# A change to a kernel

A Trainium2 kernel in raw Bass. Each change is traced through the code before it is run; then its result is given, and at the end why.

## The inputs

From the reference program:

~~~python
D_MODEL = 1024
BATCH = 1
SEQ = 256
DEPTH = 2
CTX_LEN = 256
GRID_W = 64
HEAD_DIM = 64
N_HEADS = 8
N_KV_HEADS = 2
GQA = N_HEADS // N_KV_HEADS
ATTN_WIDTH = N_HEADS * HEAD_DIM
KV_WIDTH = N_KV_HEADS * HEAD_DIM
WINDOW = 128
ATTN_BLOCK = 128
ATTN_SCALE = HEAD_DIM ** -0.5
ROPE_BASE = 10000.0
CONV_WIDTH = D_MODEL // 4
GM_WIDTH = D_MODEL // 4
GM_GROUPS = 4
GM_HEAD = GM_WIDTH // GM_GROUPS
CHUNK = 128
MIX_WIDTH = ATTN_WIDTH + CONV_WIDTH + GM_WIDTH
IN_WIDTH = ATTN_WIDTH + 2 * KV_WIDTH + 3 * CONV_WIDTH + 2 * GM_WIDTH
SPLIT_POINTS = (ATTN_WIDTH,
                ATTN_WIDTH + KV_WIDTH,
                ATTN_WIDTH + 2 * KV_WIDTH,
                ATTN_WIDTH + 2 * KV_WIDTH + CONV_WIDTH,
                ATTN_WIDTH + 2 * KV_WIDTH + 2 * CONV_WIDTH,
                ATTN_WIDTH + 2 * KV_WIDTH + 3 * CONV_WIDTH,
                ATTN_WIDTH + 2 * KV_WIDTH + 3 * CONV_WIDTH + GM_WIDTH)
N_GROUPS = 4
EXP_PER_GROUP = 8
TOP_K = 2
MOE_BLOCK = 128
def setup_inputs(seed=0):
    out = dict(first_inputs(seed))
    for name, value in second_inputs(seed + 1).items():
        if name != "x":
            out[name + "_2"] = value
    return out
def setup_inputs(seed=0):
    import zlib
    import numpy as np
    out = dict(_drawn_inputs(seed))
    spreads = {}
    factors = {'attn_sink': 8.0,
     'gm_bs': 5.396,
     'b_rg': 6.98,
     'b_re': 3.906,
     'swa_sinks_2': 8.0,
     'ssm_norm_w_2': 3.565,
     'norm_xq_w_2': 8.0,
     'norm_mem_w_2': 8.0}
    for name, (base, spread) in spreads.items():
        noise = np.random.default_rng([zlib.crc32(name.encode()), seed]).standard_normal(out[name].shape)
        drawn = base * np.exp(spread * noise) if base else spread * noise
        out[name] = __import__('jax').numpy.asarray(drawn.astype(out[name].dtype))
    for name, factor in factors.items():
        out[name] = (out[name] * factor).astype(out[name].dtype)
    return out
~~~

## The kernel

This version passes the check below. Parts that the changes do not touch are left out, as marked.

~~~python
from collections import defaultdict
from contextlib import ExitStack
import numpy as np
import concourse.bass as bass
from concourse import mybir
F32 = mybir.dt.float32
I32 = mybir.dt.int32
ALU = mybir.AluOpType
ACT = mybir.ActivationFunctionType
AX = mybir.AxisListType.X
P = 128
D = 1024
DC = D // P
DEPTH = 2
# ... lines 15 to 17 left out
E = 32
NG, EPG = 4, 8
# ... lines 20 to 23 left out
RING = 4
TILE = DC * 512
UNROLL = 4
OVERFLOW = tuple((2 * n - 1) // (P + 1) for n in (4 * P, 2 * P))
SLOT_BLOCKS = (8, 4)
XS_W = SLOT_BLOCKS[0] * P + P
NO_ROW = 4096
ADA_TILES = 12
IN2_TILES, OUT2_TILES, MEM_TILES = 12, 4, 5
STREAM = ("x0", "qb", "kb", "vb", "x1", "x2", "ga", "gb", "z0", "z1")
# ... lines 34 to 83 left out
def program(nc, d, ctx):
    def sb(name, shape, dt=F32):
        return ctx.enter_context(nc.sbuf_tensor(name, shape, dt))
    def sem(name):
        return ctx.enter_context(nc.semaphore(name))
    cst = sb("cst", [P, CONST_W])
    ring = sb("ring", [P, RING, DC, 512])
    S = sb("S", [P, 4, D])
# ... lines 92 to 94 left out
    lnB = sb("lnB", [P, 2, D])
# ... lines 96 to 100 left out
    wide = sb("wide", [P, E], I32)
# ... lines 102 to 106 left out
    ps = ctx.enter_context(nc.psum_tensor("ps", [P, 8, 512], F32))
    def const(name, w=P, off=0):
        return cst[:, _C[name] + off:_C[name] + off + w]
    ident = const("ident")
    iota = const("iota")
    class Carve:
        def __init__(self, start=0):
            self.at = start
        def __call__(self, *shape):
            n = int(np.prod(shape))
            v = scr[:, self.at:self.at + n]
            self.at += n
            assert self.at <= SCR, self.at
            if len(shape) == 2:
                v = v.rearrange("p (a b) -> p a b", a=shape[0])
            if len(shape) == 3:
                v = v.rearrange("p (a b c) -> p a b c", a=shape[0], b=shape[1])
            return v
    hT8 = hT[:, :].rearrange("p (c t) -> p c t", c=DC)
    hT16 = hT[:, :].rearrange("p (c t) -> p c t", c=16)
    xs_lo = hT[:, 0:3 * XS_W].rearrange("p (c t) -> p c t", c=3)
    cv = Carve()
# ... lines 129 to 132 left out
    cv = Carve(attn_end)
# ... lines 134 to 142 left out
    lnS = Carve(cv.at - 2056)(2, D)
    cv = Carve()
    xgT = cv(2, DC, 128)
    eb = cv(2, 512)
    gbuf = cv(2, 512)
    gT = cv(2, 4, 128)
    ysb = cv(2, D)
    xs_hi = cv(5, XS_W)
    wr = cv(DC, 36)
    rb = cv(36)
    mst = cv(ADA_TILES, P)
    cv = Carve()
    lg = cv(4, 36)
# ... lines 156 to 162 stand in the diff
    R = cv(2, 512).rearrange("p k (t e) -> p k t e", t=4)
    ov3 = cv(8, 32)
    ov4 = cv(8, 32)
    assert cv.at <= 3072, cv.at
    cv = Carve(3072)
    oh = cv(2, 4 * 32).rearrange("p k (t e) -> p k t e", t=4)
    t32 = cv(2, 4 * 32).rearrange("p k (t e) -> p k t e", t=4)
    rk = cv(160)
# ... lines 171 to 180 stand in the diff
    bo40 = cv(2, 4 * 40).rearrange("p k (t e) -> p k t e", t=4)
    u40 = cv(2, 4 * 40).rearrange("p k (t e) -> p k t e", t=4)
    un = cv(2, 4 * 32).rearrange("p k (t e) -> p k t e", t=4)
    tabf = cv(40)
    assert cv.at <= 7168, cv.at
    cv = Carve(8192)
    yg = [cv(2, D), cv(2, D)]
    cv = Carve(attn_end)
# ... lines 189 to 199 left out
    cv = Carve(attn_end)
# ... lines 201 to 212 left out
    memV = hb[:, 0:2, :].rearrange("p a (c t) -> p (a c) t", c=4)
# ... lines 214 to 235 left out
    mx = col(2)
# ... lines 237 to 243 left out
    rt = [col(4) for _ in range(12)]
    g4 = [col(16).rearrange("p (t g) -> p t g", t=4) for _ in range(3)]
# ... lines 246 to 266 left out
    memT_d = nc.dram_tensor("memT_scratch", (DEPTH, P, 2048), F32, kind="Internal").ap()
# ... lines 268 to 271 left out
    ring_full = [sem(f"ring_full{i}") for i in range(RING)]
    acc_full, acc_free = sem("acc_full"), sem("acc_free")
    av_full, av_free = sem("av_full"), sem("av_free")
    mem_rows, mem_norm, mem_out, mem_in = sem("mem_rows"), sem("mem_norm"), sem("mem_out"), sem("mem_in")
    kv_out = sem("kv_out")
# ... lines 277 to 288 left out
    ln1_in, ln2_in = sem("ln1_in"), sem("ln2_in")
    cols_ready, modc_ready = sem("cols_ready"), sem("modc_ready")
    mixed_out = sem("mixed_out")
    plan_ready, dest_ready = sem("plan_ready"), sem("dest_ready")
# ... lines 293 to 311 left out
    rows_T = sem("rows_T")
    xs_act, xs_dve = sem("xs_act"), sem("xs_dve")
    m_xc = sem("m_xc")
    m_h1, m_h3 = sem("m_h1"), sem("m_h3")
    m_e = sem("m_e")
    m_g = sem("m_g")
    m_gt, m_ge = sem("m_gt"), sem("m_ge")
    m_y, m_ye = sem("m_y"), sem("m_ye")
    m_yw = [sem("m_yw0"), sem("m_yw1")]
    tab_in, tab_out = sem("tab_in"), sem("tab_out")
    ov = [{n: sem(f"ov{l}_{n}") for n in ("w1_in", "w3_in", "w2_in", "rows_T", "h13",
# ... lines 323 to 329 left out
    def scb(n):
        return ps[:, 6 + n % 2, :]
# ... lines 332 to 345 left out
    blocks_before = [0, E]
    slot_blocks_before = [0, SLOT_BLOCKS[0]]
    released = {}
    for l in range(DEPTH):
# ... lines 350 to 355 stand in the diff
        return 16 * (6 * DEPTH + 7 * (l + 1))
    def rows_of(l):
        return 2 if l < DEPTH - 1 else 1
    def loads(l, n):
        return 16 * n * sum(rows_of(k) for k in range(l + 1))
    def memory_tile(g):
        flat = ring[:, g % RING, :, :].rearrange("p c n -> p (c n)")
# ... lines 363 to 366 left out
    def _(pe):
        T = defaultdict(int)
        mm = nc.tensor.matmul
# ... lines 370 to 389 left out
        def tile(g):
            pe.wait_ge(ring_full[g % RING], 16 * (g // RING + 1))
# ... lines 392 to 434 left out
        def gqa_score(qT, kT, lo, hi):
            def score(n, h):
                bank = sc_bank()
                o = HD * (h % 2)
                mm(bank[:, 0:hi(n) - lo(n)], qT[o:o + HD, h // 2, n * P:(n + 1) * P],
                   kT[o:o + HD, h // GQA, lo(n):hi(n)], start=True, stop=True).then_inc(sc_full, 1)
            return score
        for l in range(DEPTH):
# ... lines 443 to 490 left out
            if l == 0:
# ... lines 492 to 500 left out
                for t in range(nt):
                    queries(t)
                    if t == 0:
                        pe.wait_ge(mem_norm, 1)
                        nc.tensor.transpose(tp_bank()[:, 0:80], nmem_rows,
                                            ident[0:80, 0:80]).then_inc(tp_full, 1)
# ... lines 507 to 626 left out
            pe.wait_ge(mem_in, 16 * (2 * l + 1))
# ... lines 628 to 633 left out
            mm(bank[:, 0:E], const("ustrict"), chosen[:, 0:E], start=True, stop=True)
            for u in range(nt):
                mm(bank[:, (u + 1) * E:(nt + 1) * E], const("ones"), chosen[:, 0:(nt - u) * E], start=(u == 0),
                   stop=False)
            last = mm(bank[:, E:nt * E], const("ustrict"), chosen[:, E:nt * E], start=False, stop=True)
# ... lines 639 to 642 left out
            nb = SLOT_BLOCKS[0]
            for k in range(2):
                for t in range(nt):
                    last = mm(bank[:, 0:nb], R[:, k, t, :], bo[:, k, t, 0:nb],
                              start=(k == 0 and t == 0), stop=(k == 1 and t == nt - 1))
            last.then_inc(acc_full, 1)
            memory_keys(8 * DC - T["keys"])
            B0, G0 = blocks_before[l], baseM[l]
            pe.wait_ge(acc_free, T["acc"])
            pe.wait_ge(av_free, T["av"])
# ... lines 653 to 680 stand in the diff
                    for q in range(2 if not is_wide or cols > 512 else 1):
                        if not is_wide:
                            out = ps[64 * q:64 * q + 64, bank,
                                     0 if cols > 512 else half * q:half if cols > 512 else half * (q + 1)]
                            last = mm(out, lhs(c)[:, 0:64], w(c)[:, half * q:half * (q + 1)],
                                      start=(c == 0), stop=(c == n - 1))
                        elif cols > 512:
                            last = mm(ps[:, bank + q, :], lhs(c), w(c)[:, half * q:half * (q + 1)],
                                      start=(c == 0), stop=(c == n - 1))
                        else:
# ... lines 691 to 735 stand in the diff
            pe.wait_ge(dest_ready, l + 1)
            n_over = pe.value_load(ovid[0:1, 8:9], min_val=0, max_val=8)
            with pe.If(n_over > 0):
                with pe.Fori(0, OVERFLOW[l]) as j:
                    pe.wait_ge(o["rows_T"], j + 1)
                    pe.wait_ge(o["w1_in"], j * 16 + 16)
                    for c in range(DC):
                        mm(ps[:, 0, :], xgT[:, 0, c, :], ring[:, slots[0], c, :], start=(c == 0), stop=(c == DC - 1))
                    pe.wait_ge(o["w3_in"], j * 16 + 16)
                    for c in range(DC):
                        last = mm(ps[:, 2, :], xgT[:, 0, c, :], ring[:, slots[1], c, :], start=(c == 0),
                                  stop=(c == DC - 1))
                    last.then_inc(o["h13"], 1)
                    pe.wait_ge(o["gated"], j + 1)
                    for c in range(4):
                        last = nc.tensor.transpose(ps[:, 0, c * P:(c + 1) * P], gbuf[:, 0, c * P:(c + 1) * P], ident)
# ... lines 752 to 754 left out
                    w = ring[:, slots[2], :, :].rearrange("p (k n) x -> p k (n x)", n=2)
# ... lines 756 to 762 left out
            pe.wait_ge(mem_in, 16 * (2 * l + 2))
# ... lines 764 to 774 left out
        for l in range(DEPTH):
# ... lines 776 to 823 left out
            def running_sums():
                need("v", v_ready)
                bank = acc_bank()
                for t in range(NX):
                    mm(bank[:, 16 * t:16 * t + 16], const("uincl"), dta[:, t, :], start=True, stop=True)
                    mm(bank[:, 32 + 16 * t:48 + 16 * t], const("ones"), dta[:, t, :], start=True, stop=True)
                mm(bank[:, 64:72], const("uincl"), spf[:, 0, 0:8], start=True, stop=True)
                mm(bank[:, 72:80], const("ones"), spf[:, 0, 0:8], start=True, stop=False)
                mm(bank[:, 72:80], const("uincl"), spf[:, 1, 0:8], start=False, stop=True).then_inc(acc_full, 1)
            def fill_and_sums(i):
                if i == 8:
                    running_sums()
                if i == 12:
                    pe.wait_ge(sums_ready, l + 1)
                    nc.tensor.transpose(tp_bank()[0:80, 0:P], cs, ident).then_inc(tp_full, 1)
# ... lines 839 to 887 left out
            def carried(q):
                bank = acc_bank()
                mm(bank, xc[:, 10 + q, P:2 * P], stT[:, q, :], start=True, stop=True).then_inc(acc_full, 1)
# ... lines 891 to 971 left out
    def _(sp_):
# ... lines 973 to 978 left out
        def dense(src, n, g):
            for i in range(n):
                dst = slot(g + i)
                sp_.dma_start(dst, src(i)).then_inc(ring_full[(g + i) % RING], 16)
        for l in range(DEPTH):
# ... lines 984 to 987 left out
            if l == 0:
# ... lines 989 to 993 left out
                sp_.dma_start(lnB[:, :, :], d["mem_2"].rearrange("(t p) n -> p t n", p=P)).then_inc(mem_rows, 16)
# ... lines 995 to 1005 left out
            G0, B0 = baseM[l], blocks_before[l]
            dense(lambda i: d["moe"][l][i], 3 * UNROLL, G0)
            with sp_.Fori(0, E // UNROLL - 1) as i:
                for j in range(3 * UNROLL):
                    q = j - RING
                    s = (m_h1, m_h3, m_y)[q % 3]
                    sp_.wait_ge(s, i * UNROLL + (B0 + UNROLL + q // 3 + 1))
                    sp_.dma_start(ring[:, (G0 + j) % RING, :, :].rearrange("p c n -> p (c n)"),
                                  d["moe"][l][i * (3 * UNROLL) + (3 * UNROLL + j)]).then_inc(ring_full[(G0 + j) % RING], 16)
            o = ov[l]
            sp_.wait_ge(dest_ready, l + 1)
            n_over = sp_.value_load(ovid[0:1, 8:9], min_val=0, max_val=8)
            with sp_.If(n_over > 0):
                sp_.wait_ge(m_y, B0 + E)
# ... lines 1020 to 1028 left out
        for l in range(DEPTH):
# ... lines 1030 to 1033 left out
            sp_.wait_ge(kv_out, 16 * 2 * DEPTH)
            sp_.dma_start(dst, kv_d[l]).then_inc(ring_full[at % RING], 16)
# ... lines 1036 to 1041 left out
    def _(pool):
        T = defaultdict(int)
        def load(dst, src, s):
            pool.dma_start(dst, src).then_inc(s, 16)
# ... lines 1046 to 1056 left out
        for l in range(DEPTH):
# ... lines 1058 to 1080 left out
            def to_all(dst, k, r, s):
                load(dst, mod_d[l, r:r + 1, k * D:(k + 1) * D].to_broadcast([P, D]), s)
            rows_to_memory(GATE_ROWS)
            for r in range(nr):
                to_all(lnB[:, r, :] if l == 0 else modB[:, 2, :], 2, r, gate_in)
# ... lines 1086 to 1090 left out
            if l == 0:
                bias_rows(1, slice(4, ADA_TILES))
            pool.wait_ge(mixed_out, l + 1)
            load(lnS[:, 0, :], d["ln1_g"][l:l + 1, :].to_broadcast([P, D]), ln1_in)
            load(lnS[:, 1, :], d["ln1_b"][l:l + 1, :].to_broadcast([P, D]), ln1_in)
            load(memT.rearrange("p c t -> p (c t)"), memT_d[l], mem_in)
            for t in range(nt):
                T["h2"] += 1
                pool.wait_ge(tok_ready, T["h2"])
                pool.dma_start(tok_d[t * P:(t + 1) * P, :], hb[:, t, :]).then_inc(tok_out, 16)
                T["to"] += 16
# ... lines 1102 to 1120 stand in the diff
                                        y[:, h * 512:(h + 1) * 512], None, bounds_check=4 * nt * P - 1,
                                        oob_is_err=False).then_inc(s, 16)
            pool.wait_ge(dest_ready, l + 1)
            for b in range(E):
# ... lines 1125 to 1130 stand in the diff
            n_over = pool.value_load(ovid[0:1, 8:9], min_val=0, max_val=8)
            with pool.If(n_over > 0):
                for j in range(OVERFLOW[l]):
                    pool.wait_ge(o["y_copied"], j + 1)
                    for h in range(2):
                        rows_to_tokens(E + j, ysb[:, 0, :], h, o["y_out"])
                    pool.wait_ge(o["y_out"], 32 * (j + 1))
            pool.wait_ge(m_xc, B0 + l + E + 1)
# ... lines 1139 to 1144 left out
        def mixer_params(l):
            load(snk, d["swa_sinks_2"][l:l + 1, :].to_broadcast([P, NH]), par_in)
            load(bfd[:, 0:8], d["b_forget_2"][l:l + 1, :].to_broadcast([P, 8]), par_in)
            load(bfd[:, 8:24], d["dt_bias_2"][l:l + 1, :].to_broadcast([P, 16]), par_in)
            load(aneg, d["a_log_2"][l:l + 1, :].to_broadcast([P, 16]), par_in)
            load(dskip, d["d_skip_2"][l:l + 1, :].to_broadcast([P, 16]), par_in)
# ... lines 1151 to 1167 left out
    def _(act):
        T = defaultdict(int)
        A = nc.scalar.activation
        def copy_turned(out, n, scale=None):
# ... lines 1172 to 1174 left out
            A(out, src, ACT.Copy, scale=1.0 if scale is None else scale).then_inc(tp_free, 1)
# ... lines 1176 to 1197 left out
        for l in range(DEPTH):
            nt = 4 if l < DEPTH - 1 else NX
            if l == 0:
                act.wait_ge(c_in, 16)
                A(ce, cact[:, :, :], ACT.Exp, scale=-1.0).then_inc(c_exp, 1)
# ... lines 1203 to 1217 left out
            if l == 0:
# ... lines 1219 to 1230 left out
                for k in range(DEPTH):
                    act.dma_start(memT_d[k], modB[:, 2 * k:2 * k + 2, :].rearrange("p a b -> p (a b)")).then_inc(mem_out, 16)
# ... lines 1233 to 1249 left out
            def memory_out(dst):
                act.wait_ge(sc_full, T["sc"] + 1)
                A(dst, scb(T["sc"]), ACT.Copy).then_inc(sc_free, 1)
                T["sc"] += 1
            def keys_out(k):
                memory_out(keys_new[:, k * 512:(k + 1) * 512])
# ... lines 1256 to 1263 left out
            for_dve(lambda: A(g4[0][:, 0:nt, :], g4[0][:, 0:nt, :], ACT.Exp))
            for_dve(lambda: A(rt[4][:, 0:nt], rt[4][:, 0:nt], ACT.Exp))
            keys_out(2)
            keys_out(3)
# ... lines 1268 to 1295 stand in the diff
            n_over = act.value_load(ovid[0:1, 8:9], min_val=0, max_val=8)
            with act.If(n_over > 0):
                with act.Fori(0, OVERFLOW[l]) as j:
                    expert_tokens(0, bass.ds(j + E, 1), o["rows_T"])
                    act.wait_ge(o["h13"], j + 1)
                    A(eb[:, 0, :], ps[:, 0, :], ACT.Silu).then_inc(o["silu"], 1)
                    act.wait_ge(o["gated_turned"], j + 1)
                    A(gT[:, 0, :, :], ps[:, 0, :].rearrange("p (c x) -> p c x", c=4),
                      ACT.Copy).then_inc(o["gated_T"], 1)
            def values_out(k):
                memory_out(values[:, (k % 2) * D + k // 2 * 512:(k % 2) * D + k // 2 * 512 + 512])
# ... lines 1307 to 1313 left out
            act.dma_start(kv_d[l][:, 2048:4096], values).then_inc(kv_out, 16)
# ... lines 1315 to 1329 left out
        def weighted_stream(t, k, n, l):
            for c in (0, 4):
                weighted(0, c, t, k, l)
            A(squares, S[:, t, :], ACT.Square, accum_out=nrm[:, n, t:t + 1]).then_inc(act_to_dve, 1)
            root(n, t)
        def sums_to_memory(l):
            T["tp"] += 1
            act.wait_ge(tp_full, T["tp"])
            A(sum_rows, tpb(T["tp"] - 1)[0:80, 0:P], ACT.Copy).then_inc(tp_free, 1)
# ... lines 1339 to 1351 left out
        for l in range(DEPTH):
# ... lines 1353 to 1366 left out
            A(esk, esk, ACT.Copy).then_inc(act_to_dve, 1)
# ... lines 1368 to 1388 left out
    def _(dve):
        T = defaultdict(int)
        V = nc.vector
        def step(ins):
            T["dve"] += 1
            ins.then_inc(dve_step, 1)
            dve.wait_ge(dve_step, T["dve"])
        def go(ins):
            T["dve"] += 1
            ins.then_inc(dve_step, 1)
        def done():
# ... lines 1400 to 1404 left out
        def tt(out, a, b, op):
            return V.tensor_tensor(out, a, b, op)
        def ts(out, a, s1, s2, op0, op1=None):
            if op1 is None:
                return V.tensor_scalar(out, a, s1, None, op0)
            return V.tensor_scalar(out, a, s1, s2, op0, op1)
        def stt(out, a, s, b, op0, op1):
            return V.scalar_tensor_tensor(out=out, in0=a, scalar=s, in1=b, op0=op0, op1=op1)
# ... lines 1413 to 1418 left out
        def by_act(ins=None):
            if ins is None:
                ins = V.tensor_copy(mx[:, 1:2], mx[:, 0:1])
            ins.then_inc(dve_to_act, 1)
            T["a2d"] += 1
            dve.wait_ge(act_to_dve, T["a2d"])
# ... lines 1425 to 1512 left out
        def ask(ins):
            ins.then_inc(dve_to_act, 1)
            T["a2d"] += 1
        def answer():
            dve.wait_ge(act_to_dve, T["a2d"])
# ... lines 1518 to 1548 left out
        for l in range(DEPTH):
# ... lines 1550 to 1630 left out
            else:
# ... lines 1632 to 1639 left out
                dve.wait_ge(kv_out, 16 * 2)
# ... lines 1641 to 1710 left out
            def beside_last(i):
# ... lines 1712 to 1730 left out
                if i == 3:
                    dve.wait_ge(ln2_in, 32)
# ... lines 1733 to 1782 left out
            def bc(v, n):
                return v[:, 0:nt].unsqueeze(2).to_broadcast([P, nt, n])
            def io(n):
                return iota[:, 0:n].unsqueeze(1).to_broadcast([P, nt, n])
            def first_max(out, val, m, tmp, tmp1, n):
                step(V.tensor_reduce(m[:, 0:nt], val, AX, ALU.max))
                step(tt(tmp, val, bc(m, n), ALU.is_equal))
                step(stt(tmp, tmp, -64.0, io(n), ALU.mult, ALU.add))
                step(V.tensor_reduce(tmp1[:, 0:nt], tmp, AX, ALU.min))
                step(tt(out, tmp, bc(tmp1, n), ALU.is_equal))
            gl = lg[:, 0:nt, 0:4]
            ohg = g4[1][:, 0:nt, :]
            first_max(ohg, gl, rt[0], g4[2][:, 0:nt, :], rt[1], NG)
            step(ts(g4[2][:, 0:nt, :], ohg, 1e30, -1e30, ALU.mult, ALU.add))
            for t in range(nt):
                go(tt(em[:, t, :].rearrange("p (g e) -> p g e", g=NG),
                      lg[:, t, 4:36].rearrange("p (g e) -> p g e", g=NG),
                      g4[2][:, t, :].unsqueeze(2).to_broadcast([P, NG, EPG]), ALU.add))
            done()
            emv, ta = em[:, 0:nt, :], t32[:, 0, 0:nt, :]
            oh1, oh2 = oh[:, 0, 0:nt, :], oh[:, 1, 0:nt, :]
            first_max(oh1, emv, rt[2], ta, rt[1], E)
            step(stt(emv, oh1, -2e30, emv, ALU.mult, ALU.add))
# ... lines 1806 to 1830 stand in the diff
                return v.unsqueeze(3).to_broadcast([P, 2, nt, n])
            def io2(n):
                return iota[:, 0:n].unsqueeze(1).unsqueeze(1).to_broadcast([P, 2, nt, n])
            r, q, e, x, w_, at, row = (v[:, :, 0:nt] for v in rp[0:7])
            step(tt(tav, both(rs[:, 0:nt, :]), ohv, ALU.mult))
# ... lines 1836 to 1838 left out
            step(tt(gev, per_row(w_, 9), io2(9), ALU.is_ge))
            step(tt(bov, gev[:, :, :, 0:8], gev[:, :, :, 1:9], ALU.subtract))
            step(V.tensor_reduce(row, gev[:, :, :, 1:9], AX, ALU.add))
            step(stt(row, row, -float(P), at, ALU.mult, ALU.add))
            step(tt(R[:, :, 0:nt, :], io2(P), per_row(row, P), ALU.is_equal))
            tell(tt(bov, bov, both(const("tokid", nt).unsqueeze(2).to_broadcast([P, nt, 8])), ALU.mult), v_ready)
            nb = SLOT_BLOCKS[0]
# ... lines 1846 to 1857 stand in the diff
                step(V.reciprocal(rt[6][:, 0:nt], rt[6][:, 0:nt]))
                step(tt(gates[:, 0, 0:nt], rt[6][:, 0:nt], rt[5][:, 0:nt], ALU.mult))
                step(tt(gates[:, 1, 0:nt], gates[:, 0, 0:nt], rt[4][:, 0:nt], ALU.mult))
            def overflow_plan():
                step(ts(nov, cnt, float(P + 1), None, ALU.is_ge))
                for m in (2, 3):
# ... lines 1864 to 1872 stand in the diff
                step(tt(ov4, upto.unsqueeze(1).to_broadcast([P, no, E]), jb, ALU.is_gt))
                step(tt(ov3, ov3, ov4, ALU.mult))
                step(tt(ov4, ov3, ovs.unsqueeze(1).to_broadcast([P, no, E]), ALU.mult))
                step(V.tensor_reduce(ov1, ov4, AX, ALU.add))
                step(stt(ov1, iota[:, 0:no], float(P), ov1, ALU.mult, ALU.add))
                step(ts(ov1, ov1, float(P), float(SLOT_BLOCKS[l] * P), ALU.add, ALU.min))
                step(V.tensor_copy(starts[:, E:E + no], ov1))
                step(tt(ov3, ov3, iota[:, 0:E].unsqueeze(1).to_broadcast([P, no, E]), ALU.mult))
                step(V.tensor_reduce(ov1, ov3, AX, ALU.add))
                step(V.tensor_copy(ovid[:, 0:8], ov1))
                step(V.tensor_copy(ovid[:, 8:9], upto[:, E - 1:E]))
            def of_expert(out, table):
                step(tt(tav, both(table), ohv, ALU.mult))
                step(V.tensor_reduce(out, tav, AX, ALU.add))
            bov40, u40v, unv, R0v = (v[:, :, 0:nt, :] for v in (bo40, u40, un, R0))
            def table_part(k):
                if k == 0:
                    of_expert(r, rkv)
                    step(ts(q, r, float(P), None, ALU.is_ge))
                    step(ts(w_, q, -1.0, 1.0, ALU.mult, ALU.add))
                if k == 1:
                    step(tt(bov40[:, :, :, 0:E], ohv, per_row(w_, E), ALU.mult))
                    for m in (2, 3):
                        step(ts(w_, r, float(m * P), None, ALU.is_ge))
                        step(tt(q, q, w_, ALU.add))
                if k == 2:
                    of_expert(x, ovx.unsqueeze(1).to_broadcast([P, nt, E]))
                if k == 3:
                    step(stt(r, q, -float(P), r, ALU.mult, ALU.add))
                    step(tt(x, x, q, ALU.add))
                    step(ts(q, q, 1.0, None, ALU.min))
                    step(tt(x, x, q, ALU.mult))
                    step(tt(bov40[:, :, :, E:E + 8], per_row(x, 8),
                            iota[:, 1:9].unsqueeze(1).unsqueeze(1).to_broadcast([P, 2, nt, 8]), ALU.is_equal))
                if k == 4:
                    for j in range(2):
                        step(ts(e[:, j, :], const("tokid", nt), 4.0, float(2 * j - NO_ROW), ALU.mult, ALU.add))
                    step(tt(u40v, bov40, per_row(e, E + 8), ALU.mult))
                if k == 5:
                    step(tt(unv, u40v[:, :, :, 0:E], bov40[:, :, :, 0:E], ALU.add))
                    step(tt(unv, unv, nar.unsqueeze(1).unsqueeze(1).to_broadcast([P, 2, nt, E]), ALU.mult))
                if k == 6:
# ... lines 1915 to 1921 stand in the diff
                tell(V.tensor_copy(ytab[:, 1, :], tabf), dest_ready)
            B0, K0 = blocks_before[l], slot_blocks_before[l]
# ... lines 1924 to 1955 stand in the diff
                dve.wait_ge(m_yw[p], 32 * ((B0 + E) // 2) + 16)
            with dve.If(n_over > 0):
                with dve.Fori(0, OVERFLOW[l]) as j:
                    dve.wait_ge(o["silu"], j + 1)
                    tt(gbuf[:, 0, :], ps[:, 2, :], eb[:, 0, :], ALU.mult).then_inc(o["gated"], 1)
                    dve.wait_ge(o["y"], j + 1)
                    V.tensor_copy(ysb[:, 0, :].rearrange("p (n x) -> p n x", n=2),
                                  ps[:, 6:8, :]).then_inc(o["y_copied"], 1)
                    dve.wait_ge(o["y_out"], j * 32 + 32)
            dve.wait_ge(last_in, loads(l, 1))
            for t in range(2):
                combine(l, t)
                if l == DEPTH - 1:
                    dve.wait_ge(ln2_in, 32 * DEPTH)
                    tell(affine(t, lnB[:, 0, :], lnB[:, 1, :]), h_ready)
            if l == DEPTH - 1:
                tell(V.tensor_copy(mx[:, 1:2], mx[:, 0:1]), phase)
                dve.wait_ge(kv_out, 16 * 2 * DEPTH)
        for l in range(DEPTH):
# ... lines 1975 to 1982 left out
            def take(k):
                bank, what, part = acc_job(), STREAM[k // 2], k % 2
# ... lines 1985 to 2257 left out
~~~

## The check

Each version is built for the chip and then run in the instruction-level simulator with its race detector on. The run must end, and the outputs must be finite and agree with the reference within bounds. A version can fail by a data race, a semaphore race, a deadlock, NaN or inf, wrong values, a read of memory that it has not written, or a refusal by the build. The simulator fills memory that was never written with NaN and refuses most reads of bytes that still belong to an earlier tile.

## Change 1, to the kernel above

~~~diff
--- before.py
+++ after.py
@@ -156,7 +156,7 @@
     em = cv(4, 32)
     mem_ = cv(4, 32)
     rs = cv(4, 32)
-    sums = [cv(64), cv(64)]
+    sums = [cv(2, 64), cv(2, 64)]
     ovs = cv(32)
     ge = cv(2, 36).rearrange("p k (t e) -> p k t e", t=4)
     bo = cv(2, 32).rearrange("p k (t e) -> p k t e", t=4)
@@ -171,10 +171,13 @@
     nov = cv(32)
     wid = cv(32)
     ovx = cv(32)
-    startf = cv(32)
+    pr = cv(2, E)
+    first = cv(2, E)
+    ovb = cv(32)
+    moved = cv(32)
     nar = cv(32)
     assert cv.at <= 4096, cv.at
-    keys_new = Carve(4096)(2048)
+    keys_new = lnB[:, :, :].rearrange("p a b -> p (a b)")
     memT = Carve(8192)(DC, 256)
     cv = Carve(5120)
     R0 = cv(2, 512).rearrange("p k (t e) -> p k t e", t=4)
@@ -350,6 +353,11 @@
         for b in range(E):
             for k, s in enumerate((m_h1, m_h3, m_y)):
                 released[baseM[l] + 3 * b + k] = (s, blocks_before[l] + b + 1)
+    def blocks_beside(l, u):
+        return range(1, 2) if u == 0 else range(2 * u, min(2 * u + 2, SLOT_BLOCKS[l]))
+    def block_banks(k):
+        u = k // 2
+        return (4, 5) if k < 2 or k % 2 == 0 else ((1, 3), (2, 0))[u % 2]
     def par_a(l):
         return 16 * 6 * (l + 1)
     def par_b(l):
@@ -653,28 +661,29 @@
             pe.wait_ge(tp_free, T["tp"])
             pe.wait_ge(sc_free, T["sc"])
             K0 = slot_blocks_before[l]
-            for k in range(SLOT_BLOCKS[l]):
+            def turn_block(k):
                 pe.wait_ge(rows_in[k % 4], 16 * (K0 // 4 + k // 4 + 1))
-                if k >= 2:
-                    pe.wait_ge(xs_act, K0 + k - 1)
-                    pe.wait_ge(xs_dve, 2 * (K0 + k - 1))
-                for j in range(3):
-                    for i in range(3 if j < 2 else 2):
-                        c = 3 * j + i
-                        last = nc.tensor.transpose(ps[:, 4 * (k % 2) + j, i * P:(i + 1) * P],
+                for j, bank in enumerate(block_banks(k)):
+                    for i in range(4):
+                        c = 4 * j + i
+                        last = nc.tensor.transpose(ps[:, bank, i * P:(i + 1) * P],
                                                    hb[:, k % 4, c * P:(c + 1) * P], ident)
                     last.then_inc(rows_T, 1)
-            pe.wait_ge(xs_act, K0 + SLOT_BLOCKS[l])
-            pe.wait_ge(xs_dve, 2 * (K0 + SLOT_BLOCKS[l]))
-            pe.wait_ge(tab_in, l + 1)
-            table = ps[:, 5, :]
-            pairs = [(k, t) for k in range(2) for t in range(nt)]
-            mm(table[:, 0:E + 8], R0[:, 0, 0, :], u40[:, 0, 0, :], start=True, stop=False)
-            for k, t in pairs:
-                mm(table[64:P, 0:E], R0[:, k, t, 0:64], un[:, k, t, :], start=False, stop=False)
-            for k, t in pairs[1:]:
-                last = mm(table[:, 0:E + 8], R0[:, k, t, :], u40[:, k, t, :], start=False, stop=(k, t) == pairs[-1])
-            last.then_inc(tab_out, 1)
+            def blocks_taken(n):
+                pe.wait_ge(xs_act, K0 + n)
+                pe.wait_ge(xs_dve, K0 + n)
+            def output_table():
+                pe.wait_ge(tab_in, l + 1)
+                table = ps[:, 3, :]
+                pairs = [(k, t) for k in range(2) for t in range(nt)]
+                mm(table[:, 0:E + 8], R0[:, 0, 0, :], u40[:, 0, 0, :], start=True, stop=False)
+                for k, t in pairs:
+                    mm(table[64:P, 0:E], R0[:, k, t, 0:64], un[:, k, t, :], start=False, stop=False)
+                for k, t in pairs[1:]:
+                    last = mm(table[:, 0:E + 8], R0[:, k, t, :], u40[:, k, t, :], start=False,
+                              stop=(k, t) == pairs[-1])
+                last.then_inc(tab_out, 1)
+            turn_block(0)
             def products(bank, w, n, cols, lhs, is_wide):
                 half = cols // 2
                 for c in range(n):
@@ -691,45 +700,60 @@
                             last = mm(ps[:, bank, :], lhs(c), w(c), start=(c == 0), stop=(c == n - 1))
                 return last
             pe.wait_ge(plan_ready, l + 1)
-            with pe.Fori(0, E // UNROLL) as i:
+            def expert(u, i, peeled):
+                p = u % 2
+                def moe_tile(k):
+                    q = G0 + 3 * u + k
+                    pe.wait_ge(ring_full[q % RING], i * 48 + 16 * (q // RING + 1))
+                    return ring[:, q % RING, :, :]
+                b = i * UNROLL + (B0 + u)
+                if peeled and u > 0:
+                    pe.wait_ge(dest_ready, l + 1)
+                    blocks_taken(blocks_beside(l, u - 1).stop if blocks_beside(l, u - 1) else SLOT_BLOCKS[l])
+                pe.wait_ge(m_xc, i * UNROLL + (B0 + l + u + 1))
+                w = (moe_tile(0), moe_tile(1))
+                is_wide = pe.value_load(wide[0:1, bass.ds(i * UNROLL + u, 1)], min_val=0, max_val=1)
+                def up(flag):
+                    for k, (bank, done) in enumerate(((p, m_h1), (2 + p, m_h3))):
+                        products(bank, lambda c: w[k][:, c, :], DC, 512, lambda c: xgT[:, p, c, :],
+                                 flag).then_inc(done, 1)
+                with pe.If(is_wide > 0):
+                    up(True)
+                with pe.Else():
+                    up(False)
+                if peeled:
+                    for k in blocks_beside(l, u):
+                        if k < 2 or k % 2 == 0:
+                            blocks_taken(k)
+                        turn_block(k)
+                    if u == 0:
+                        output_table()
+                pe.wait_ge(m_g, b + 1)
+                w2_ = moe_tile(2).rearrange("p (k n) x -> p k (n x)", n=2)
+                def down(flag):
+                    for c in range(4):
+                        bank, o = p + 2 * (c // 2), (c % 2) * P
+                        if flag:
+                            last = nc.tensor.transpose(ps[:, bank, o:o + P],
+                                                       gbuf[:, p, c * P:(c + 1) * P], ident)
+                        else:
+                            r = slice(64 * (c // 2), 64 * (c // 2) + 64)
+                            last = nc.tensor.transpose(ps[:, bank, o:o + 64],
+                                                       gbuf[r, p, c * P:(c + 1) * P], ident[r, r])
+                    last.then_inc(m_gt, 1)
+                    pe.wait_ge(m_ge, b + 1)
+                    products(6, lambda c: w2_[:, c, :], 4, D, lambda c: gT[:, p, c, :],
+                             flag).then_inc(m_y, 1)
+                with pe.If(is_wide > 0):
+                    down(True)
+                with pe.Else():
+                    down(False)
+            for u in range(UNROLL):
+                expert(u, 0, True)
+            blocks_taken(SLOT_BLOCKS[l])
+            with pe.Fori(1, E // UNROLL) as i:
                 for u in range(UNROLL):
-                    p = u % 2
-                    def moe_tile(k):
-                        q = G0 + 3 * u + k
-                        pe.wait_ge(ring_full[q % RING], i * 48 + 16 * (q // RING + 1))
-                        return ring[:, q % RING, :, :]
-                    b = i * UNROLL + (B0 + u)
-                    pe.wait_ge(m_xc, i * UNROLL + (B0 + l + u + 1))
-                    w = (moe_tile(0), moe_tile(1))
-                    is_wide = pe.value_load(wide[0:1, bass.ds(i * UNROLL + u, 1)], min_val=0, max_val=1)
-                    def up(flag):
-                        for k, (bank, done) in enumerate(((p, m_h1), (2 + p, m_h3))):
-                            products(bank, lambda c: w[k][:, c, :], DC, 512, lambda c: xgT[:, p, c, :],
-                                     flag).then_inc(done, 1)
-                    with pe.If(is_wide > 0):
-                        up(True)
-                    with pe.Else():
-                        up(False)
-                    pe.wait_ge(m_g, b + 1)
-                    w2_ = moe_tile(2).rearrange("p (k n) x -> p k (n x)", n=2)
-                    def down(flag):
-                        for c in range(4):
-                            bank, o = p + 2 * (c // 2), (c % 2) * P
-                            if flag:
-                                last = nc.tensor.transpose(ps[:, bank, o:o + P],
-                                                           gbuf[:, p, c * P:(c + 1) * P], ident)
-                            else:
-                                r = slice(64 * (c // 2), 64 * (c // 2) + 64)
-                                last = nc.tensor.transpose(ps[:, bank, o:o + 64],
-                                                           gbuf[r, p, c * P:(c + 1) * P], ident[r, r])
-                        last.then_inc(m_gt, 1)
-                        pe.wait_ge(m_ge, b + 1)
-                        products(6, lambda c: w2_[:, c, :], 4, D, lambda c: gT[:, p, c, :],
-                                 flag).then_inc(m_y, 1)
-                    with pe.If(is_wide > 0):
-                        down(True)
-                    with pe.Else():
-                        down(False)
+                    expert(u, i, False)
             pe.wait_ge(m_ye, B0 + E)
             o = ov[l]
             slots = [(G0 + 3 * E + k) % RING for k in range(3)]
@@ -1102,19 +1126,20 @@
             pool.wait_ge(mod_used, l + 1)
             for r in range(nr):
                 to_all(modB[:, r, :], 5, r, last_in)
-            load(lnB[:, 0, :], d["ln2_g"][l:l + 1, :].to_broadcast([P, D]), ln2_in)
-            load(lnB[:, 1, :], d["ln2_b"][l:l + 1, :].to_broadcast([P, D]), ln2_in)
             pool.wait_ge(tok_out, T["to"])
             pool.wait_ge(idx_ready, l + 1)
             B0, K0 = blocks_before[l], slot_blocks_before[l]
-            for k in range(SLOT_BLOCKS[l]):
+            def gather(k):
                 if k >= 4:
-                    pool.wait_ge(rows_T, 3 * (K0 + k - 3))
+                    pool.wait_ge(rows_T, 2 * (K0 + k - 3))
                 pool.indirect_dma_start(hb[:, k % 4, :], None, tok_d,
                                         bass.IndirectOffsetOnAxis(ap=slot_tok[:, k:k + 1], axis=0)
                                         ).then_inc(rows_in[k % 4], 16)
-            pool.wait_ge(rows_T, 3 * (K0 + SLOT_BLOCKS[l]))
-            load(memV.rearrange("p c t -> p (c t)"), memT_d[l], mem_in)
+            for k in range(min(6, SLOT_BLOCKS[l])):
+                gather(k)
+            pool.wait_ge(kv_out, 16 * (2 * l + 1))
+            load(lnB[:, 0, :], d["ln2_g"][l:l + 1, :].to_broadcast([P, D]), ln2_in)
+            load(lnB[:, 1, :], d["ln2_b"][l:l + 1, :].to_broadcast([P, D]), ln2_in)
             halves = ys_d.rearrange("r (h n) -> (r h) n", h=2)
             def rows_to_tokens(b, y, h, s):
                 pool.indirect_dma_start(halves, bass.IndirectOffsetOnAxis(ap=ytab[:, h, b:b + 1], axis=0),
@@ -1125,6 +1150,12 @@
                 pool.wait_ge(m_ye, B0 + b + 1)
                 for h in range(2):
                     rows_to_tokens(b, ysb[:, b % 2, :], h, m_yw[b % 2])
+                if b == 0:
+                    for k in range(6, SLOT_BLOCKS[l]):
+                        gather(k)
+                if b == UNROLL - 1:
+                    pool.wait_ge(rows_T, 2 * (K0 + SLOT_BLOCKS[l]))
+                    load(memV.rearrange("p c t -> p (c t)"), memT_d[l], mem_in)
             for p in range(2):
                 pool.wait_ge(m_yw[p], 32 * ((B0 + E) // 2) + 16)
             o = ov[l]
@@ -1268,28 +1299,43 @@
             act.wait_ge(sc_free, T["sc"])
             act.dma_start(kv_d[l][:, 0:2048], keys_new).then_inc(kv_out, 16)
             B0, K0 = blocks_before[l], slot_blocks_before[l]
-            for k in range(SLOT_BLOCKS[l]):
-                act.wait_ge(rows_T, 3 * (K0 + k) + 1)
-                A(xs_lo[:, :, k * P:(k + 1) * P], ps[:, 4 * (k % 2), 0:384].rearrange("p (c x) -> p c x", c=3),
-                  ACT.Copy).then_inc(xs_act, 1)
-            act.wait_ge(xs_act, K0 + SLOT_BLOCKS[l])
-            act.wait_ge(xs_dve, 2 * (K0 + SLOT_BLOCKS[l]))
+            def take_block(k):
+                act.wait_ge(rows_T, 2 * (K0 + k) + 1)
+                bank, c = ps[:, block_banks(k)[0], :], slice(k * P, (k + 1) * P)
+                A(xs_lo[:, :, c], bank[:, 0:384].rearrange("p (c x) -> p c x", c=3), ACT.Copy)
+                A(xs_hi[:, 0, c], bank[:, 384:512], ACT.Copy).then_inc(xs_act, 1)
+            def blocks_taken(n):
+                act.wait_ge(xs_act, K0 + n)
+                act.wait_ge(xs_dve, K0 + n)
             def expert_tokens(p, index, done):
                 at = act.value_load(starts[0:1, index], min_val=0, max_val=SLOT_BLOCKS[l] * P)
                 A(xgT[:, p, 0:3, :], xs_lo[:, :, bass.ds(at, P)], ACT.Copy)
                 A(xgT[:, p, 3:8, :], xs_hi[:, :, bass.ds(at, P)], ACT.Copy).then_inc(done, 1)
+            def gated_out(p, b):
+                act.wait_ge(m_gt, b + 1)
+                A(gT[:, p, :, :].rearrange("p (b c) x -> p b (c x)", b=2), ps[:, p:p + 3:2, 0:256],
+                  ACT.Copy).then_inc(m_ge, 1)
+            take_block(0)
+            blocks_taken(1)
             act.wait_ge(plan_ready, l + 1)
             expert_tokens(0, slice(0, 1), m_xc)
-            with act.Fori(0, E // UNROLL) as i:
+            for u in range(UNROLL):
+                p = u % 2
+                act.wait_ge(m_h1, B0 + u + 1)
+                A(eb[:, p, :], ps[:, p, :], ACT.Silu).then_inc(m_e, 1)
+                for k in blocks_beside(l, u):
+                    take_block(k)
+                gated_out(p, B0 + u)
+                blocks_taken(blocks_beside(l, u).stop if blocks_beside(l, u) else SLOT_BLOCKS[l])
+                expert_tokens(1 - p, slice(u + 1, u + 2), m_xc)
+            with act.Fori(1, E // UNROLL) as i:
                 for u in range(UNROLL):
                     p = u % 2
                     b = i * UNROLL + (B0 + u)
                     act.wait_ge(m_h1, b + 1)
                     A(eb[:, p, :], ps[:, p, :], ACT.Silu).then_inc(m_e, 1)
                     expert_tokens(1 - p, bass.ds(i * UNROLL + u + 1, 1), m_xc)
-                    act.wait_ge(m_gt, b + 1)
-                    A(gT[:, p, :, :].rearrange("p (b c) x -> p b (c x)", b=2), ps[:, p:p + 3:2, 0:256],
-                      ACT.Copy).then_inc(m_ge, 1)
+                    gated_out(p, b)
             o = ov[l]
             act.wait_ge(m_xc, B0 + l + E + 1)
             act.wait_ge(dest_ready, l + 1)
@@ -1806,25 +1852,33 @@
             first_max(oh2, emv, rt[3], ta, rt[1], E)
             tell(tt(mem_[:, 0:nt, :], oh1, oh2, ALU.add), v_ready)
             for a in sums:
-                go(V.memset(a[:, 0:32], 0.0))
+                go(V.memset(a[:, :, 0:32], 0.0))
             done()
-            def running_sum(x):
-                a, b = sums
-                step(V.tensor_copy(a[:, 32:64], x))
+            def running_sums(x):
+                n = x.shape[1]
+                a, b = (v[:, 0:n, :] for v in sums)
+                step(V.tensor_copy(a[:, :, 32:64], x))
                 k = 1
                 while k < E:
-                    step(tt(b[:, 32:64], a[:, 32:64], a[:, 32 - k:64 - k], ALU.add))
+                    step(tt(b[:, :, 32:64], a[:, :, 32:64], a[:, :, 32 - k:64 - k], ALU.add))
                     a, b = b, a
                     k *= 2
-                return a[:, 32:64]
+                return a[:, :, 32:64]
             ohv, tav = oh[:, :, 0:nt, :], t32[:, :, 0:nt, :]
             bank = acc_job()
             step(V.tensor_copy(rk[:, 4 * E:5 * E], bank[:, nt * E:(nt + 1) * E]))
             read(V.tensor_copy(rk[:, 0:nt * E], bank[:, 0:nt * E]))
             cnt = rk[:, 4 * E:5 * E]
             rkv = rk[:, 0:nt * E].rearrange("p (t e) -> p t e", t=nt)
-            step(tt(startf, running_sum(cnt), cnt, ALU.subtract))
-            step(tt(rs[:, 0:nt, :], rkv, startf.unsqueeze(1).to_broadcast([P, nt, E]), ALU.add))
+            step(ts(pr[:, 0, :], cnt, float(P), None, ALU.min))
+            step(tt(pr[:, 1, :], cnt, pr[:, 0, :], ALU.subtract))
+            upto = running_sums(pr)
+            step(tt(first, upto, pr, ALU.subtract))
+            step(ts(ovb, first[:, 1, :], upto[:, 0, E - 1:E], -float(P), ALU.add, ALU.add))
+            step(tt(moved, ovb, first[:, 0, :], ALU.subtract))
+            step(stt(rs[:, 0:nt, :], rkv, float(P), moved.unsqueeze(1).to_broadcast([P, nt, E]), ALU.is_ge, ALU.mult))
+            step(tt(rs[:, 0:nt, :], rs[:, 0:nt, :], rkv, ALU.add))
+            step(tt(rs[:, 0:nt, :], rs[:, 0:nt, :], first[:, 0, :].unsqueeze(1).to_broadcast([P, nt, E]), ALU.add))
             def both(v):
                 return v.unsqueeze(1).to_broadcast([P, 2, nt, v.shape[-1]])
             def per_row(v, n):
@@ -1846,12 +1900,16 @@
             bank = acc_job()
             read(V.tensor_copy(slot_tok[:, 0:nb], bank[:, 0:nb]))
             tell(V.tensor_copy(mx[:, 1:2], mx[:, 0:1]), idx_ready)
-            step(V.tensor_copy(starts[:, 0:E], startf))
+            step(V.tensor_copy(starts[:, 0:E], first[:, 0, :]))
             step(ts(wid, cnt, 65.0, None, ALU.is_ge))
             tell(V.tensor_copy(wide[:, :], wid), plan_ready)
+            def ask_gate_exps():
+                step(tt(g4[0][:, 0:nt, :], gl, bc(rt[0], NG), ALU.subtract))
+                ask(V.tensor_copy(mx[:, 1:2], mx[:, 0:1]))
+                step(tt(rt[4][:, 0:nt], rt[3][:, 0:nt], rt[2][:, 0:nt], ALU.subtract))
+                ask(V.tensor_copy(mx[:, 1:2], mx[:, 0:1]))
             def gate_values():
-                by_act(tt(g4[0][:, 0:nt, :], gl, bc(rt[0], NG), ALU.subtract))
-                by_act(tt(rt[4][:, 0:nt], rt[3][:, 0:nt], rt[2][:, 0:nt], ALU.subtract))
+                answer()
                 step(V.tensor_reduce(rt[5][:, 0:nt], g4[0][:, 0:nt, :], AX, ALU.add))
                 step(V.reciprocal(rt[5][:, 0:nt], rt[5][:, 0:nt]))
                 step(ts(rt[6][:, 0:nt], rt[4][:, 0:nt], 1.0, None, ALU.add))
@@ -1864,9 +1922,9 @@
                     step(ts(nar, cnt, float(m * P + 1), None, ALU.is_ge))
                     step(tt(nov, nov, nar, ALU.add))
                 step(ts(nar, wid, -1.0, 1.0, ALU.mult, ALU.add))
-                upto = running_sum(nov)
+                upto = running_sums(nov.unsqueeze(1))[:, 0, :]
                 step(tt(ovx, upto, nov, ALU.subtract))
-                step(stt(ovs, ovx, -float(P), startf, ALU.mult, ALU.add))
+                step(stt(ovs, ovx, -float(P), ovb, ALU.mult, ALU.add))
                 no = 8
                 jb = iota[:, 0:no].unsqueeze(2).to_broadcast([P, no, E])
                 step(tt(ov3, ovx.unsqueeze(1).to_broadcast([P, no, E]), jb, ALU.is_le))
@@ -1915,7 +1973,7 @@
                     tell(tt(R0v, io2(P), per_row(r, P), ALU.is_equal), tab_in)
             def rows_of_outputs():
                 dve.wait_ge(tab_out, l + 1)
-                step(ts(tabf, ps[:, 5, 0:E + 8], float(NO_ROW), None, ALU.add))
+                step(ts(tabf, ps[:, 3, 0:E + 8], float(NO_ROW), None, ALU.add))
                 step(V.tensor_copy(ytab[:, 0, :], tabf))
                 step(ts(tabf, tabf, 1.0, None, ALU.add))
                 step(stt(tabf[:, 0:E], nar, float(NO_ROW), tabf[:, 0:E], ALU.mult, ALU.add))
@@ -1924,32 +1982,40 @@
             end = SLOT_BLOCKS[l] * P
             T["sc"] += 8
             T["sc_free"] += 8
-            gate_values()
+            ask_gate_exps()
             overflow_plan()
             dve.wait_ge(sc_full, T["sc"] - 4)
             go(V.memset(xs_hi[:, :, end:end + P], 0.0))
             go(V.memset(xs_lo[:, :, end:end + P], 0.0))
             done()
-            for k in range(SLOT_BLOCKS[l]):
-                for j, n in ((1, 3), (2, 2)):
-                    dve.wait_ge(rows_T, 3 * (K0 + k) + j + 1)
-                    V.tensor_copy(xs_hi[:, 3 * j - 3:3 * j - 3 + n, k * P:(k + 1) * P],
-                                  ps[:, 4 * (k % 2) + j, 0:n * P].rearrange("p (c x) -> p c x", c=n)).then_inc(xs_dve, 1)
-                if k == 0:
-                    dve.wait_ge(kv_out, 16 * (2 * l + 1))
-                for part in range(7 * k // SLOT_BLOCKS[l], 7 * (k + 1) // SLOT_BLOCKS[l]):
-                    table_part(part)
-            rows_of_outputs()
-            with dve.Fori(0, E // UNROLL) as i:
+            def take_block(k):
+                dve.wait_ge(rows_T, 2 * (K0 + k) + 2)
+                V.tensor_copy(xs_hi[:, 1:5, k * P:(k + 1) * P],
+                              ps[:, block_banks(k)[1], :].rearrange("p (c x) -> p c x", c=4)).then_inc(xs_dve, 1)
+            def gated(p, b):
+                dve.wait_ge(m_e, b + 1)
+                dve.wait_ge(m_h3, b + 1)
+                tt(gbuf[:, p, :], ps[:, 2 + p, :], eb[:, p, :], ALU.mult).then_inc(m_g, 1)
+            def outputs(p, b, written):
+                dve.wait_ge(m_y, b + 1)
+                dve.wait_ge(m_yw[p], written)
+                V.tensor_copy(ysb[:, p, :].rearrange("p (n x) -> p n x", n=2), ps[:, 6:8, :]).then_inc(m_ye, 1)
+            take_block(0)
+            for part in range(7):
+                table_part(part)
+            for u in range(UNROLL):
+                gated(u % 2, B0 + u)
+                for k in blocks_beside(l, u):
+                    take_block(k)
+                if u == 0:
+                    rows_of_outputs()
+                outputs(u % 2, B0 + u, 32 * ((B0 + u) // 2) + 16)
+                if u == 1:
+                    gate_values()
+            with dve.Fori(1, E // UNROLL) as i:
                 for u in range(UNROLL):
-                    p = u % 2
-                    b = i * UNROLL + (B0 + u)
-                    dve.wait_ge(m_e, b + 1)
-                    dve.wait_ge(m_h3, b + 1)
-                    tt(gbuf[:, p, :], ps[:, 2 + p, :], eb[:, p, :], ALU.mult).then_inc(m_g, 1)
-                    dve.wait_ge(m_y, b + 1)
-                    dve.wait_ge(m_yw[p], i * 64 + (32 * ((B0 + u) // 2) + 16))
-                    V.tensor_copy(ysb[:, p, :].rearrange("p (n x) -> p n x", n=2), ps[:, 6:8, :]).then_inc(m_ye, 1)
+                    gated(u % 2, i * UNROLL + (B0 + u))
+                    outputs(u % 2, i * UNROLL + (B0 + u), i * 64 + (32 * ((B0 + u) // 2) + 16))
             o = ov[l]
             n_over = dve.value_load(ovid[0:1, 8:9], min_val=0, max_val=8)
             for p in range(2):
~~~

### Trace

1. The hunks, in order.
 - `sums` grows from 64 to 2x64 words each. `startf` goes; `pr`, `first`, `ovb`, `moved` arrive. `keys_new` moves from scratch 4096 into `lnB`.
 - `blocks_beside` and `block_banks` are added.
 - PE: a block is turned into two banks of four chunks. The table moves from bank 5 to bank 3. Experts 0-3 are peeled, and blocks and table are placed beside them.
 - Pool: gathers are split, the `lnB` load moves behind `kv_out`, and the `memV` load moves to b == 3.
 - ACT: `take_block` writes `xs_lo` and `xs_hi[:, 0]`; the first four experts are peeled.
 - DVE: two running sums at once, overflow rows moved behind the first rows, gate exps asked early, `xs_dve` one per block, peeled experts.

2. Space. From 0: lg 144, em/mem_/rs 384 (528), sums 256 (784), ovs 32 (816), ge 72 (888), bo 64 (952), R 1024 (1976), ov3 and ov4 512 (2488), under 3072. From 3072: oh and t32 512 (3584), rk 160 (3744), nov/wid/ovx 96 (3840), pr and first 128 (3968), ovb, moved, nar 96 (4064), under 4096. The region at 5120 ends at 7080. Both asserts hold.

3. Overlays: xgT 0-2048, eb 2048-3072, gbuf 3072-4096, gT 4096-5120, ysb 5120-7168, xs_hi 7168-12928. Does ACT overwrite planning data when it starts expert 0 early? It writes xgT[0] (0-1024) after `blocks_taken(1)`, which needs `xs_dve` K0+1. DVE's `take_block(0)` follows `overflow_plan()`, the last user of sums, ovs, ov3 and ov4. `ask_gate_exps` reads lg even earlier. The table parts afterwards use rk, oh, t32, ovx, nar, R0, bo40, u40, un: none below 3072. `rp` is declared in left-out lines; the fully printed carve from 0 does not contain it.

4. Does gbuf or ysb destroy table inputs? `gated(0)` writes 3072-3584 (oh, t32) after all seven parts. `nar` at 4032 is in gbuf[1], written at u=1, after `rows_of_outputs()`. ysb[0] covers R0, which PE reads until `tab_out`; DVE waits on that first. tabf is in ysb[1], written at u=1. All three are ordered.

5. Do experts read rows not yet taken? `first[0]` is the exclusive sum of min(cnt,128), so expert u starts at 128u or less and touches blocks 0..u. ACT waits: before expert 0, 1 block; then 2; after range(2,4), 4; after range(4,6), 6; after range(6,8), 8. In layer 1: 1, 2, 4, then empty ranges give 4. The pad is memset and stepped by `done()` before DVE's block 0. No unwritten columns are read. ACT's `xs_lo` copy has no increment, but the later ACT copy has one; ScalarE is strict FIFO, and `blocks_taken` gives the same-engine wait.

6. PSUM. Blocks 0,1,2,4,6 use (4,5); 3 and 7 use (2,0); 5 uses (1,3). Before 1: `blocks_taken(1)`; before 2: 2; before 4: 4; before 6: 6. Block 3 is turned in expert 1, whose banks are 1 and 3; expert 0's 0 and 2 were emptied by `m_ge`. Expert 2 writes 0 and 2 only after `blocks_taken(4)`. Block 5 uses expert 1's emptied 1 and 3; expert 3 waits for 6. Block 7 uses 2 and 0; the loop starts behind `blocks_taken(8)`. The Trainium skill's PSUM page says two engines in one bank and quadrant collide even on reads. For block 3, ACT reads 2, DVE reads 0, and PE's down pass writes 1 and 3. No pair meets.

7. Table in bank 3: expert 0 uses 0, 2, then 6, 7. DVE reads it before `dest_ready`, and expert 1, which writes bank 3, waits for that. The first matmul has start=True and no other group is open in that bank.

8. Is there a cycle? PE expert 0: up needs `m_xc`, which needs block 0 and the plan. Block 1 needs only block 0 taken and its initial gather. The table needs `tab_in`, signalled before DVE waits for `m_e`. Down needs `m_g`. DVE takes block 1, reads the table, then waits for `m_y`. ACT takes block 1 before `m_gt`. Pool gather 4 waits rows_T 2(K0+1), gather 5 waits 2(K0+2), reached in expert 0 without Pool's help. Gathers 6 and 7 wait for blocks 2 and 3, turned in expert 1; `outputs(1)` needs no new write from b=1. Expert 3 then finds them. `outputs(2)` needs b=0's write, issued before gather 6. The chain ends.

9. Counts: rows_T now rises 2 a block; ACT waits +1, DVE +2. For layer 1 K0=8 gives 17 and 18. rows_in is 16*(2+0+1)=48, the third use. One gather is in flight per slot. `m_yw` in the peel is 32*((B0+u)//2)+16, the loop's value at i=0; `Fori(1, ...)` continues it.

10. `lnB` as key store. Writers are ACT's `keys_out`, reader the DMA counted by `kv_out`; Pool waits 16*(2l+1), i.e. 16 or 48. The value DMA of the layer is issued later than the `memV` load behind it, so it cannot fill the count. Are earlier `lnB` readers finished? Layer 0's gate rows feed the residual, then the router; the exact place where the key matmuls start is left out. Does `dve.wait_ge(ln2_in, 32)` in `beside_last` lock? It would if it ran in layer 0 before the router, since that load now follows the keys. Its constant is layer 0's total, and layer 0's closing combine does no affine, so the wait fits layer 1. The calling lines are left out; no failure is claimed.

11. Removed wait: DVE's `kv_out` protected the keys at 4096-6144 from R0; the keys no longer lie there. ACT's `xs_hi[:, 0]` blocks cover 7168-8192, clear of memT at 8192. DVE writes memT's bytes only after `sc_full`.

12. Values. A rank r>=128 gets r+ovb = (r-128) + sum0 + first1. An overflow start is ovb - 128*ovx + 128j + 128, the same origin. Five doublings stay inside the zeroed 32 columns. `ts` takes a [P,1] pointer with an immediate, which VectorE allows. `nov.unsqueeze(1)` gives n=1. Slots total 1024 and 512, as before.

13. Gates: two asks raise the count by two; ACT's two exps are placed before `keys_out(2)`. DVE waits for both in `answer()`; g4[0] and rt[4] are untouched between.

14. Weighing. No printed line fails. The riskiest access is `keys_new` in `lnB`, closed towards the new load by `pool.wait_ge(kv_out, 16 * (2 * l + 1))`; its earlier readers rest partly on unseen lines. A pass is expected.

Verdict before the run: it passes the check (chance of passing: 79 in 100).

### Result

The version passed the check. It also gave the right result on a Trainium2 chip.

## Why change 1 passed

A near version failed with a data race:

~~~text
PsumBankConflict: PSUM bank conflict (core 0): Activation READ(ps) and the earlier DVE READ(ps) both use PSUM bank 4, partitions 0-31, and nothing orders them: the earlier instruction is DVE instruction #447 and engine Activation is only synchronized with DVE instructions through #418.
Prior Instruction I-11320 : DVE TensorCopy wait:S[rows_T]>=1 out=[dt.float32@scr_set+7168:[[14900, 128], [1, 128]]] in=[dt.float32@ps_set+2432:[[4096, 128], [1, 128]]]  update:S[xs_dve]++1
[cut]
~~~

From that version to this one:

~~~diff
--- before.py
+++ after.py
@@ -358,5 +358,5 @@
     def block_banks(k):
         u = k // 2
-        return (4, 5) if k < 2 or k % 2 == 0 else (1 - u % 2, 3 - u % 2)
+        return (4, 5) if k < 2 or k % 2 == 0 else ((1, 3), (2, 0))[u % 2]
     def par_a(l):
         return 16 * 6 * (l + 1)
@@ -672,5 +672,5 @@
             def blocks_taken(n):
                 pe.wait_ge(xs_act, K0 + n)
-                pe.wait_ge(xs_dve, 2 * (K0 + n))
+                pe.wait_ge(xs_dve, K0 + n)
             def output_table():
                 pe.wait_ge(tab_in, l + 1)
@@ -1302,9 +1302,10 @@
             def take_block(k):
                 act.wait_ge(rows_T, 2 * (K0 + k) + 1)
-                A(xs_lo[:, :, k * P:(k + 1) * P],
-                  ps[:, block_banks(k)[0], 0:384].rearrange("p (c x) -> p c x", c=3), ACT.Copy).then_inc(xs_act, 1)
+                bank, c = ps[:, block_banks(k)[0], :], slice(k * P, (k + 1) * P)
+                A(xs_lo[:, :, c], bank[:, 0:384].rearrange("p (c x) -> p c x", c=3), ACT.Copy)
+                A(xs_hi[:, 0, c], bank[:, 384:512], ACT.Copy).then_inc(xs_act, 1)
             def blocks_taken(n):
                 act.wait_ge(xs_act, K0 + n)
-                act.wait_ge(xs_dve, 2 * (K0 + n))
+                act.wait_ge(xs_dve, K0 + n)
             def expert_tokens(p, index, done):
                 at = act.value_load(starts[0:1, index], min_val=0, max_val=SLOT_BLOCKS[l] * P)
@@ -1989,9 +1990,7 @@
             done()
             def take_block(k):
-                (lo, hi), c = block_banks(k), slice(k * P, (k + 1) * P)
-                dve.wait_ge(rows_T, 2 * (K0 + k) + 1)
-                V.tensor_copy(xs_hi[:, 0, c], ps[:, lo, 384:512]).then_inc(xs_dve, 1)
                 dve.wait_ge(rows_T, 2 * (K0 + k) + 2)
-                V.tensor_copy(xs_hi[:, 1:5, c], ps[:, hi, :].rearrange("p (c x) -> p c x", c=4)).then_inc(xs_dve, 1)
+                V.tensor_copy(xs_hi[:, 1:5, k * P:(k + 1) * P],
+                              ps[:, block_banks(k)[1], :].rearrange("p (c x) -> p c x", c=4)).then_inc(xs_dve, 1)
             def gated(p, b):
                 dve.wait_ge(m_e, b + 1)
~~~

The easiest place to break it is the split of each turned block between ACT and DVE. `turn_block` puts four chunks in each bank of `block_banks(k)`. ACT reads all of the first bank: `bank[:, 0:384]` into `xs_lo`, then `bank[:, 384:512]` into `xs_hi[:, 0, c]`. DVE reads only `block_banks(k)[1]`, after `rows_T` reaches `2 * (K0 + k) + 2`. For block 0 that is bank 4 for ACT and bank 5 for DVE.

In the near version DVE also copied `ps[:, lo, 384:512]` on the same `rows_T` value that released ACT's copy of `0:384`. Offset 2432 is 4*512 + 384, which is bank 4, and `rows_T>=1` fits block 0. The message names DVE #447 and an Activation read with nothing ordering them; that the Activation read is `take_block(0)`'s is likely. The message decides the case. The Trainium skill's PSUM page agrees that reads against reads collide, disjoint columns included.

With one DVE copy per block, both engines' `blocks_taken` correctly wait for `xs_dve` at `K0 + n`. PE reuses a block's banks only after both counts. The changed pairs `((1, 3), (2, 0))` do not touch bank 4, so they do not explain the message.

The trace in hindsight. The forecast was right. Step 6 decided it: it states that even reads collide and separates ACT's bank from DVE's. It spells this out only for block 3, and never names DVE's single read of `block_banks(k)[1]` as the line protecting banks 4 and 5, where the near version failed.

Step 8 is false in one detail. It says of the waits for gathers 4 and 5 "reached in expert 0", but gather 4's 2(K0+1) is already reached by `turn_block(0)`, before expert 0; only gather 5's 2(K0+2) needs block 1.

Step 10 rested on left-out lines for earlier `lnB` readers and for where `beside_last` is called; step 3 did so for `rp`. The pass shows no checked fault there in this run, but does not display those lines.

To carry over. When evacuation of a PSUM tile is split between ACT and DVE, list the bank each instruction reads and the semaphore value that releases it; disjoint columns of one bank are no protection, even for two reads.
